# A change to a kernel

A Trainium2 kernel in Tile for eight cores. Each change is traced through the code before it is run; then its result is given, and at the end why.

## The inputs

From the reference program:

~~~python
D_MODEL = 1024
BATCH = 1
SEQ = 512
DEPTH = 2
N_ATTN_HEADS = 8
HEAD_DIM = 64
ATTN_WIDTH = N_ATTN_HEADS * HEAD_DIM
LRU_WIDTH = D_MODEL // 2
LRU_BLOCKS = 8
LRU_BLOCK = LRU_WIDTH // LRU_BLOCKS
LRU_CONV = 4
LRU_C = 8.0
CONV_WIDTH = D_MODEL // 2
CONV_KERNEL = 31
MOBA_BLOCK = 256
MOBA_TOPK = 3
MOBA_QCHUNK = 64
IDX_HEADS = 8
IDX_DIM = 64
DSA_TOPK_MAX = 256
DSA_QCHUNK = 128
REL_BUCKETS = 32
REL_MAX_EXACT = REL_BUCKETS // 2
REL_MAX_DIST = 128
D_FF = 2816
EPS = 1e-6
NEG = -1e30
EVEN_SPLITS = (LRU_WIDTH, LRU_WIDTH, ATTN_WIDTH, ATTN_WIDTH, ATTN_WIDTH)
ODD_SPLITS = (2 * CONV_WIDTH, ATTN_WIDTH, ATTN_WIDTH, ATTN_WIDTH, IDX_HEADS * IDX_DIM, IDX_DIM, IDX_HEADS)
kernel_name = 'hybrid_rglru_moba_conformer_dsa_macaron'
~~~

The reference program's inputs, by name, type and shape, before any split over the cores:

~~~text
x: bfloat16 [1, 512, 1024]
rel_bias: bfloat16 [32, 8]
ffn1_norm: bfloat16 [2, 1024]
ffn1_w_gate: bfloat16 [2, 1024, 2816]
ffn1_w_up: bfloat16 [2, 1024, 2816]
ffn1_w_down: bfloat16 [2, 2816, 1024]
mix_norm: bfloat16 [2, 1024]
ffn2_norm: bfloat16 [2, 1024]
ffn2_w_gate: bfloat16 [2, 1024, 2816]
ffn2_w_up: bfloat16 [2, 1024, 2816]
ffn2_w_down: bfloat16 [2, 2816, 1024]
ev_w_in: bfloat16 [1, 1024, 2560]
ev_conv_w: bfloat16 [1, 4, 512]
ev_conv_b: bfloat16 [1, 512]
ev_ra_w: bfloat16 [1, 8, 64, 64]
ev_ra_b: bfloat16 [1, 512]
ev_ix_w: bfloat16 [1, 8, 64, 64]
ev_ix_b: bfloat16 [1, 512]
ev_lambda: bfloat16 [1, 512]
ev_q_norm: bfloat16 [1, 64]
ev_k_norm: bfloat16 [1, 64]
ev_w_out: bfloat16 [1, 1024, 1024]
od_w_in: bfloat16 [1, 1024, 3144]
od_dw_w: bfloat16 [1, 31, 512]
od_dw_b: bfloat16 [1, 512]
od_ln_g: bfloat16 [1, 512]
od_ln_b: bfloat16 [1, 512]
od_q_norm: bfloat16 [1, 64]
od_k_norm: bfloat16 [1, 64]
od_w_out: bfloat16 [1, 1024, 1024]
~~~

## The kernel

This version passes the check below. Parts that the changes do not touch are left out, as marked.

~~~python
import math
import numpy as np
import concourse.bass as bass
from concourse import mybir
dt = mybir.dt
Act = mybir.ActivationFunctionType
Alu = mybir.AluOpType
AX = mybir.AxisListType
GROUPS = [list(range(8))]
EIGHT = ("core_a", "core_b", "hbm")
EPS = 1e-6
NEG = -1e30
SEQ = 512
NCH = 2
N = SEQ // NCH
NB = N // 128
NT = N // 8
HG = 128 // NT
NG = 8 // HG
FB = [(0, 128), (128, 128), (256, 96)]
RS = 256.0
# ... lines 22 to 37 left out
def kernel(tc, ins, outs):
    nc = tc.nc
    V, S, G, PE, SY = nc.vector, nc.scalar, nc.gpsimd, nc.tensor, nc.sync
    out = outs[0]
    f32, f16, bf = dt.float32, dt.float16, dt.bfloat16
    pid = nc.partition_id()
# ... lines 44 to 49 left out
    oh_t = nc.inline_tensor(oh.astype(ml_dtypes.bfloat16), "tbl_onehot")
# ... lines 51 to 58 left out
    tp_t = nc.inline_tensor(tp.reshape(8 * NCH * 2 * NT, 1), "tbl_pos")
# ... lines 60 to 70 left out
    mt_t = nc.inline_tensor(mt, "tbl_misc")
    es_t = nc.inline_tensor(es.reshape(8, NG * 128), "tbl_hsel")
    from contextlib import ExitStack
    with ExitStack() as ctx:
        wp = ctx.enter_context(tc.sbuf_pool(name="wp", bufs=1))
        sp = ctx.enter_context(tc.sbuf_pool(name="sp", bufs=1))
# ... lines 77 to 80 left out
        pd = ctx.enter_context(tc.psum_pool(name="pd", bufs=2))
        ps_ = ctx.enter_context(tc.psum_pool(name="ps", bufs=2))
        def t32(shape, d=f32):
            return p32.tile(shape, d, name="t32")
        def tb(shape, d=f32):
            return ts.tile(shape, d, name="tb", bufs=3)
        def t16(shape, d=f16):
            return p16.tile(shape, d, name="t16")
# ... lines 89 to 91 left out
            return pd.tile([128, 512], f32, name="dn")
        def smps():
            return ps_.tile([128, 512], f32, name="sm")
        xo = [sp.tile([NT, 1024], bf, name="xo%d" % c) for c in range(NCH)]
        eyef = wp.tile([128, 128], f32, name="eyef")
        gst = wp.tile([48, 128], bf, name="gst")
        xr8 = ins["x"][0].rearrange("(a r p) f -> a (r p) f", r=8, p=16)
        for c in range(NCH):
            SY.dma_start(out=xo[c][:], in_=xr8[c * NB:(c + 1) * NB, bass.ds(pid * 16, 16), :])
        S.dma_start(out=eyef[:], in_=eye_t[:, :])
# ... lines 102 to 191 stand in the diff
        gT16 = wp.tile([128, 48], f32, name="gT16")
        vT = wp.tile([128, 64], f32, name="vT")
        T = wp.tile([128, 512], bf, name="T")
        dwd = wp.tile([128, 16, 64], f16, name="dwd")
        cmask = [wp.tile([2 * NT, 256], bf, name="cmask%d" % c) for c in range(NCH)]
        cl = wp.tile([64, 4], f32, name="cl")
        nb = wp.tile([64, 2], f32, name="nb")
        ncl = wp.tile([64, 2], f32, name="ncl")
        qg = {nm: wp.tile([128, 1], f32, name="qg" + nm) for nm in ("evqk", "odqk")}
        xT = [wp.tile([128, 8, NT], f32, name="xT%d" % c) for c in range(NCH)]
        def lnexp_set():
            S.preload_act_table_set("natural_log_exp_and_others")
        def tanh_set():
            S.preload_act_table_set("exp_and_others")
        def gcol(which, layer, t=None):
            o = which * 16 + layer * 8
            return (t or gT16)[:, o:o + 8]
        def vcol(nm, lo=0, hi=64, off=0):
            return vT[lo:hi, row[nm] + off:row[nm] + off + 1]
        def newton(o, i, P, F, lo=0, scale=1.0, eps=EPS):
            x = ts.tile([128, F], f32, name="nwx")[lo:lo + P, :]
            t = ts.tile([128, F], f32, name="nwt")[lo:lo + P, :]
            V.tensor_scalar(out=x, in0=i, scalar1=scale, scalar2=eps, op0=Alu.mult, op1=Alu.add)
            ti = t.bitcast(dt.int32)
            V.tensor_scalar(out=ti, in0=x.bitcast(dt.int32), scalar1=1, scalar2=None, op0=Alu.arith_shift_right)
            V.tensor_scalar(out=o.bitcast(dt.int32), in0=ti, scalar1=-1.0, scalar2=float(0x5f3759df), op0=Alu.mult, op1=Alu.add)
            for _ in range(2):
# ... lines 219 to 224 stand in the diff
                for o, i, kind, pat in sends:
                    inc += cc.remote_dma_broadcast_einops(o, i, remote_sem=cc.sems[0], **{kind: pat})
                cc.wait_inc(cc.sems[0], inc, acquire=[dst])
        class St:
            pass
        st = [St() for _ in range(NCH)]
# ... lines 231 to 233 left out
        def rview(t, lo=0, hi=128):
            return t[lo:hi].rearrange("q r (a p) -> q a r p", p=16)
        def tok(ap):
            return ap.rearrange("q (a r p) -> q a r p", a=NB, p=16)
        progs = [[] for _ in range(NCH)]
        def seg(c, name, fn, pe=0.0, dve=0.0, lat=0.3, need=()):
# ... lines 240 to 245 stand in the diff
            V.tensor_copy(eyeh[:], eyef[:])
            p = smps()
            PE.matmul(p[:, 0:48], gst[:], eyeb[0:48, 0:48], start=True, stop=True)
            V.tensor_copy(gT[:], p[:, 0:48])
            V.tensor_scalar(out=gT16[:], in0=p[:, 0:48], scalar1=1.0 / 16, scalar2=None, op0=Alu.mult)
        def setup1():
            p = smps()
            PE.matmul(p[:, 0:64], vst[:], eyeb[0:64, 0:64], start=True, stop=True)
            V.tensor_copy(vT[:], p[:, 0:64])
            for nm in qg:
                V.tensor_copy(qg[nm][:], vT[:, row[nm]:row[nm] + 1])
                V.tensor_scalar(out=qg[nm][0:64, :], in0=qg[nm][0:64, :], scalar1=0.125, scalar2=None, op0=Alu.mult)
            lam = vcol("lam")
# ... lines 259 to 265 left out
            V.tensor_scalar(out=nb[:], in0=vT[0:64, row["rab"]:row["rab"] + 2], scalar1=0.5, scalar2=None, op0=Alu.mult)
# ... lines 267 to 285 left out
                G.tensor_scalar(out=dwd[:, j, :], in0=dbl, scalar1=vT[:, row["dw"] + j:row["dw"] + j + 1], scalar2=None, op0=Alu.mult)
        def x0(c):
# ... lines 288 to 291 left out
        def send_h(c, g, hl):
            s = st[c]
            x = xT[c]
            s.own = sp.tile([128, 2, 8, NT], f16, name="own%d" % c)
            s.hT = sp.tile([128, 8, 2, 8, NT], f16, name="hT%d" % c)
            gb = g.unsqueeze(2).to_broadcast([128, 8, NT])
            if hl:
                xg = t32([128, 8, NT])
                V.tensor_tensor(out=xg[:], in0=x[:], in1=gb, op=Alu.mult)
                S.activation(s.own[:, 0], xg[:], Act.Copy)
                V.tensor_tensor(out=s.own[:, 1], in0=xg[:], in1=s.own[:, 0], op=Alu.subtract)
                coll("h%d" % c, s.hT[:], [(s.hT[:].rearrange("p r l k t -> p r (l k t)"), s.own[:].rearrange("p l k t -> p (l k t)"), "repeat", "R p f -> S p R f")])
            else:
                V.tensor_tensor(out=s.own[:, 0], in0=x[:], in1=gb, op=Alu.mult)
# ... lines 306 to 319 stand in the diff
            s = st[c]
            wg, wu, wd = W[key]
            o, m = FB[mb]
            npass = 2 if first else 1
            if mb == 0:
                s.ah = sp.tile([128, 3, N], f16, name="ah%d" % c)
                if first:
                    s.al = sp.tile([128, 3, N], f16, name="al%d" % c)
            p = mmps()
            for j, wt in enumerate((wg, wu)):
                for kb in range(8):
                    for ip in range(npass):
                        PE.matmul(p[0:m, j * N:(j + 1) * N], wt[:, kb, o:o + m], hview(s.hT, ip, kb), start=(kb == 0 and ip == 0), stop=(kb == 7 and ip == npass - 1))
            pg, pu = p[0:m, 0:N], p[0:m, N:2 * N]
# ... lines 334 to 347 stand in the diff
            nl = 2 if first else 1
            part = sp.tile([128, 8, 2, 4, NT], f16, name="part%s%d" % ("" if hf == 0 else "b", c))
            rcv = sp.tile([128, 8, 2, 4, NT], f16, name="rcv%s%d" % ("A" if hf == 0 else "B", c))
            if hf == 0:
                s.rcv = []
            s.rcv.append(rcv)
            for pr in range(2):
                p = dnps()
                for f2 in range(2):
                    fb = hf * 4 + pr * 2 + f2
# ... lines 358 to 363 left out
                dst = part[:, :, 0, pr * 2:pr * 2 + 2, :].rearrange("q r f (a p) -> q (f a) r p", p=16)
# ... lines 365 to 373 left out
        def ffn_red(c, hf, first):
            s = st[c]
            nl = 2 if first else 1
            F = 4 * NT
            p = smps()
            for r in range(8):
                for l in range(nl):
                    PE.matmul(p[:, 0:F], eyeh[:], s.rcv[hf][:, r, l].rearrange("p k t -> p (k t)"), start=(r == 0 and l == 0), stop=(r == 7 and l == nl - 1))
            xf = xT[c][:, hf * 4:hf * 4 + 4, :]
            pv = p[:, 0:F].rearrange("q (k t) -> q k t", k=4)
            t = t32([128, 4, NT])
            V.scalar_tensor_tensor(out=t[:], in0=pv, scalar=0.5, in1=s.r[:].unsqueeze(1).to_broadcast([128, 4, NT]), op0=Alu.mult, op1=Alu.mult)
            V.tensor_tensor(out=xf, in0=t[:], in1=xf, op=Alu.add)
        def add_ffn(c, key, first, nxt):
# ... lines 388 to 394 stand in the diff
                seg(c, P + "r%d" % hf, lambda c=c, hf=hf: ffn_red(c, hf, first), pe=0.5 * k, dve=0.4, lat=0.2, need=(P + "d%d" % hf,))
            if nxt:
# ... lines 397 to 403 stand in the diff
            for kb in range(8):
                for ip in range(2):
                    PE.matmul(p[:, 0:N], w[:, kb, 0:128], hview(s.hT, ip, kb), start=(kb == 0 and ip == 0), stop=(kb == 7 and ip == 1))
            s.qkr = t32([128, N])
# ... lines 408 to 420 stand in the diff
                V.tensor_copy(rx[:].rearrange("p (h d) -> p h d", h=2), s.rq[:, 2 * b:2 * b + 2].unsqueeze(2).to_broadcast([128, 2, 64]))
                s.rx.append(rx)
        def qk_fin(c, gname, KA, KL):
            s = st[c]
            p = smps()
            for b in range(NB):
# ... lines 427 to 442 stand in the diff
            for kb in range(8):
                PE.matmul(p[0:64, 0:N], w[:, kb, o:o + 64], hview(s.hT, 0, kb), start=(kb == 0), stop=(kb == 7))
            s.vt = t16([64, N])
            V.tensor_tensor(out=tok(s.vt[:]), in0=tok(p[0:64, 0:N]), in1=rview(s.rT, 0, 64), op=Alu.mult)
        def v_tr(c, VV):
            s = st[c]
            p = smps()
            for a in range(NB):
                PE.matmul(p[:, a * 64:(a + 1) * 64], s.vt[:, a * 128:(a + 1) * 128], eyeh[0:64, 0:64], start=True, stop=True)
            S.activation(VV[:, c * NB:(c + 1) * NB, :].rearrange("p a d -> p (a d)"), p[:, 0:NB * 64], Act.Copy)
        def att_l(c, a, KA, KL, masked):
# ... lines 454 to 465 left out
            P = t16([128, 512])
# ... lines 467 to 471 left out
        def att_t(c, a):
# ... lines 473 to 475 left out
            P, D = s.att[a]
# ... lines 477 to 479 left out
            PT = t16([128, 512])
            h = max(128, kw // 2 // 128 * 128)
            V.tensor_copy(PT[:, 0:h], pt[:, 0:h])
            if kw > h:
                S.activation(PT[:, h:kw], pt[:, h:kw], Act.Copy)
            s.att[a] = PT
        def att_o(c, a, VV):
            s = st[c]
            i = c * NB + a
            po = smps()
# ... lines 490 to 499 stand in the diff
            w = W[key]
            for fb in range(8):
                for r in range(8):
                    PE.matmul(p[:, fb * NT:(fb + 1) * NT], w[:, r, fb * 128:(fb + 1) * 128], s.yr[:, r, :], start=(r == 0), stop=(r == 7))
            xf = xT[c][:].rearrange("p k t -> p (k t)")
            V.tensor_tensor(out=xf, in0=p[:, 0:8 * NT], in1=xf, op=Alu.add)
        m0 = St()
        def m0_init():
            m0.KA = sp.tile([128, 512], f16, name="KA")
            m0.KL = sp.tile([128, 512], f16, name="KL")
            V.memset(m0.KL[64:128, :], 0.0)
            m0.VV = sp.tile([128, 4, 64], f16, name="VV")
            m0.xrp = sp.tile([64, 3 + 512], f32, name="isc0")
            V.memset(m0.xrp[:, 0:3], 0.0)
            m0.H = sp.tile([128, 512], f32, name="isc1")
        def m0_xg(c):
# ... lines 516 to 521 stand in the diff
                PE.matmul(p[:, 0:N], w[:, kb, 192:320], hview(s.hT, 0, kb), start=(kb == 0), stop=(kb == 7))
            V.tensor_tensor(out=tok(m0.xrp[:, 3 + c * N:3 + (c + 1) * N]), in0=tok(p[0:64, 0:N]), in1=rview(s.rT, 0, 64), op=Alu.mult)
            s.ga = t32([128, N])
            V.tensor_tensor(out=tok(s.ga[64:128, :]), in0=tok(p[64:128, 0:N]), in1=rview(s.rT, 64, 128), op=Alu.mult)
        def m0_conv(c):
            s = st[c]
            xc = t32([64, N])
            xrp = m0.xrp
            V.tensor_scalar(out=xc[:], in0=xrp[:, c * N:c * N + N], scalar1=vcol("cw"), scalar2=vcol("cb"), op0=Alu.mult, op1=Alu.add)
            for k in range(1, 4):
                V.scalar_tensor_tensor(out=xc[:], in0=xrp[:, c * N + k:c * N + k + N], scalar=vcol("cw", off=k), in1=xc[:], op0=Alu.mult, op1=Alu.add)
            s.xc = xc
            s.xh = t16([64, N])
            S.activation(s.xh[:], xc[:], Act.Copy)
        def m0_lg(c):
            s = st[c]
            p = mmps()
# ... lines 539 to 565 stand in the diff
            H = m0.H
            V.scalar_tensor_tensor(out=s.li[:], in0=s.li[:], scalar=0.5, in1=s.th[:], op0=Alu.mult, op1=Alu.mult)
            V.tensor_tensor_scan(out=H[0:64, cs], data0=s.la[:], data1=s.li[:], initial=(0.0 if c == 0 else H[0:64, c * N - 1:c * N]), op0=Alu.mult, op1=Alu.add)
            S.activation(H[64:128, cs], H[0:64, cs], Act.Copy, scale=0.5)
            V.tensor_tensor(out=s.y[64:128].rearrange("q r (a p) -> q a r p", p=16), in0=tok(H[64:128, cs]), in1=tok(s.ga[64:128, :]), op=Alu.mult)
        def add_m0(c):
            P = "m0."
# ... lines 573 to 592 stand in the diff
            m1.KA = sp.tile([128, 512], f16, name="KA")
            m1.KL = sp.tile([128, 512], f16, name="KL")
            V.memset(m1.KL[64:128, :], 0.0)
            m1.VV = sp.tile([128, 4, 64], f16, name="VV")
            m1.KI = sp.tile([128, 512], f16, name="KI")
            m1.KIL = sp.tile([128, 512], f16, name="KIL")
            V.memset(m1.KIL[64:128, :], 0.0)
            m1.cp = sp.tile([128, 30 + 512], f16, name="cp")
            V.memset(m1.cp[:, 0:30], 0.0)
        def m1_qi(c):
            s = st[c]
# ... lines 604 to 640 left out
        def m1_ki(c):
            s = st[c]
            wq = W["odqi"]
            cs = slice(c * N, (c + 1) * N)
# ... lines 645 to 664 left out
        def m1_isc(c):
            s = st[c]
            kh = (c + 1) * N // 2
            pi = dnps()
# ... lines 669 to 671 left out
            s.isc = sp.tile([2 * NT, 256], f32, name="isc%d" % c)
# ... lines 673 to 684 left out
        def m1_mask(c):
# ... lines 686 to 693 left out
            mk = t16([2 * NT, 256], bf)
            V.tensor_scalar(out=mk[:, 0:kh], in0=s.isc[:, 0:kh], scalar1=thr[:], scalar2=NEG, op0=Alu.is_lt, op1=Alu.mult)
            s.MK = sp.tile([128, NB, 512], bf, name="MK%d" % c)
            coll("y%d" % c, s.MK[:], [(s.MK[:, a, h * kh:(h + 1) * kh], mk[h * NT + a * 16:h * NT + (a + 1) * 16, 0:kh], "repeat", "R p k -> S (R p) k") for a in range(NB) for h in range(2)])
        def m1_cg(c):
            s = st[c]
            w = W["od"]
            p = mmps()
            for kb in range(8):
                PE.matmul(p[:, 0:N], w[:, kb, 128:256], hview(s.hT, 0, kb), start=(kb == 0), stop=(kb == 7))
# ... lines 704 to 711 stand in the diff
        def m1_dw(c):
            s = st[c]
            cp = m1.cp
# ... lines 715 to 720 left out
            for a in range(NB):
                S.activation(s.y[64:128, :, a * 16:(a + 1) * 16], p[0:64, a * 128:(a + 1) * 128].rearrange("q (r p) -> q r p", p=16), Act.Identity, bias=vcol("dwb"))
        def m1_ln1(c):
            s = st[c]
            p = smps()
            for r in range(8):
                PE.matmul(p[64:128, 0:NT], onesb[64:128, 0:64], s.yc[64:128, r, :], start=(r == 0), stop=(r == 7))
            s.mu = ts.tile([128, 2, NT], f32, name="mu")
            V.tensor_scalar(out=s.mu[64:128, 0, :], in0=p[64:128, 0:NT], scalar1=2.0 * RS, scalar2=None, op0=Alu.mult)
            s.cen = t32([128, 8, NT])
            V.tensor_tensor(out=s.cen[64:128], in0=s.yc[64:128], in1=s.mu[64:128, 0, :].unsqueeze(1).to_broadcast([64, 8, NT]), op=Alu.subtract)
            s.c2 = t16([128, 8, NT], bf)
            S.activation(s.c2[64:128], s.cen[64:128], Act.Square)
        def m1_ln2(c):
            s = st[c]
# ... lines 736 to 759 stand in the diff
            seg(c, P + "qi", lambda: m1_qi(c), pe=2.2, dve=0.9, lat=0.3, need=("m1.h0",))
            seg(c, P + "wi", lambda: m1_wi(c), pe=0.5, dve=0.4, lat=0.2)
            seg(c, P + "wi2", lambda: m1_wi2(c), pe=0.2, dve=0.4, lat=0.2, need=(P + "wi",))
            seg(c, P + "ki", lambda: m1_ki(c), pe=1.9, dve=1.0, lat=0.6, need=("m1.h",))
            for g in range(NG):
                seg(c, P + "s%d" % g, lambda g=g: m1_score(c, g), pe=0.25 * (c + 1), lat=0.7, need=(P + "ki", P + "qi"))
            seg(c, P + "isc", lambda: m1_isc(c), pe=1.0 * (c + 1), dve=0.4 * (c + 1), lat=0.2, need=(P + "s%d" % (NG - 1), P + "wi2"))
# ... lines 767 to 780 stand in the diff
                if it % 2 == 1 and other:
                    n_, f_, a_, b_, l_, d_ = other.pop(0)
                    seg(c, n_, f_, a_, b_, l_, d_)
            seg(c, P + "mask", lambda: m1_mask(c), dve=1.4, lat=1.6, need=(P + "top15",))
            for n_, f_, a_, b_, l_, d_ in other:
                seg(c, n_, f_, a_, b_, l_, d_)
            for a in range(NB):
                seg(c, P + "l%d" % a, lambda a=a: att_l(c, a, m1.KA, m1.KL, True), pe=0.15 * 4 * (c * NB + a + 1) / 2, dve=0.8, lat=0.8, need=(P + "fin", P + "mask"))
            for a in range(NB):
                seg(c, P + "t%d" % a, lambda a=a: att_t(c, a), pe=0.3, dve=0.4, lat=0.4, need=(P + "l%d" % a, P + "vt"))
            for a in range(NB):
# ... lines 792 to 815 left out
        for c in range(NCH):
            add_ffn(c, "f10", True, ("m0", (1, 0), True, "f10.r1"))
            if c == 0:
                seg(0, "s2", lambda: (setup2(), m0_init()), pe=0.5, dve=1.5)
            add_m0(c)
            add_ffn(c, "f20", False, ("f11", (0, 1), False, "f20.r1"))
            add_ffn(c, "f11", False, ("m1", (1, 1), True, "f11.r1"))
            if c == 0:
                seg(0, "m1i", m1_init, dve=0.5)
            add_m1(c)
            add_ffn(c, "f21", False, None)
            seg(c, "out", lambda c=c: outp(c), pe=1.8, dve=0.6, need=("f21.r1",))
        order = []
# ... lines 829 to 835 stand in the diff
            for c in range(NCH):
                if ptr[c] >= len(progs[c]):
                    continue
                name, fn, pe, dve, lat, need = progs[c][ptr[c]]
                if (c, name) in FORCE and FORCE[(c, name)] not in done:
                    continue
                if c > 0 and name.startswith(("m0.", "m1.")) and not name.endswith((".h", ".h0")) and (0, name) not in done:
                    continue
                t = max([ready[c][n] for n in need] or [0.0])
                if pe > 0:
# ... lines 846 to 852 stand in the diff
            if pe > 0:
                pe_free = t + pe
# ... lines 855 to 858 left out
            ready[c][name] = e + lat
            done.add((c, name))
            ptr[c] += 1
            order.append((c, name, fn, t))
        E = mybir.EngineType
# ... lines 864 to 866 stand in the diff
~~~

## The check

Each version is built for the chip and then run in the instruction-level simulator with its race detector on. The run must end, and the outputs must be finite and agree with the reference within bounds. A version can fail by a data race, a semaphore race, a deadlock, NaN or inf, wrong values, a read of memory that it has not written, or a refusal by the build. The simulator fills memory that was never written with NaN and refuses most reads of bytes that still belong to an earlier tile. Tile gives a tile its slot at its first write; tiles of one tag take their slots in the order in which the code first writes them, while other ready work may be reordered; a deadlock over slots is found when the kernel is built.

## Change 1, to the kernel above

~~~diff
--- before.py
+++ after.py
@@ -102,90 +102,98 @@
         for j, nm in enumerate(("ffn1_norm", "mix_norm", "ffn2_norm")):
             S.dma_start(out=gst[j * 16:(j + 1) * 16, :], in_=ins[nm][:, :].rearrange("l (k p) -> (l k) p", p=128))
         W = {}
-        def load_ffn(key, pre, layer, tag):
+        def dma(dst, src):
+            V.memset(dst[0:1] if len(dst.shape) == 2 else dst[0:1, 0:1], 0.0)
+            SY.dma_start(out=dst, in_=src)
+        def load_up(key, pre, layer, tag, gate=True):
             wg = wp.tile([128, 8, 352], bf, name="wg" + tag)
             wu = wp.tile([128, 8, 352], bf, name="wu" + tag)
+            W[key] = [wg, wu, None]
+            for t, nm in ((wg, "_w_gate"), (wu, "_w_up")):
+                (dma if gate else SY.dma_start)(t[:], ins[pre + nm][layer].rearrange("(k p) f -> p k f", p=128))
+        def load_down(key, pre, layer, tag):
             wd = wp.tile([128, 3, 1024], bf, name="wd" + tag)
-            SY.dma_start(out=wg[:], in_=ins[pre + "_w_gate"][layer].rearrange("(k p) f -> p k f", p=128))
-            SY.dma_start(out=wu[:], in_=ins[pre + "_w_up"][layer].rearrange("(k p) f -> p k f", p=128))
             d = ins[pre + "_w_down"][layer]
-            SY.dma_start(out=wd[:, 0:2, :], in_=d[0:256, :].rearrange("(k p) f -> p k f", p=128))
-            SY.dma_start(out=wd[0:96, 2, :], in_=d[256:352, :])
-            W[key] = (wg, wu, wd)
+            dma(wd[:, 0:2, :], d[0:256, :].rearrange("(k p) f -> p k f", p=128))
+            dma(wd[0:96, 2, :], d[256:352, :])
+            W[key][2] = wd
         def load_cols(key, src, segs, dyn):
-            t = wp.tile([128, 8, sum(n for _, n in segs)], bf, name="wc" + key)
-            o = 0
-            for s0, n in segs:
+            if key not in W:
+                W[key] = wp.tile([128, 8, sum(n for _, _, n in segs)], bf, name="wc" + key)
+            t = W[key]
+            for o, s0, n in segs:
                 sl = src[:, bass.ds(pid * 64 + s0, n)] if dyn else src[:, s0:s0 + n]
-                SY.dma_start(out=t[:, :, o:o + n], in_=sl.rearrange("(k p) f -> p k f", p=128))
-                o += n
-            W[key] = t
-        def load_wout(key, src):
-            t = wp.tile([128, 8, 1024], bf, name="wo")
-            SY.dma_start(out=t[0:64, :, :], in_=src[512:1024, :].rearrange("(r p) f -> p r f", p=64))
-            SY.dma_start(out=t[64:128, :, :], in_=src[0:512, :].rearrange("(r p) f -> p r f", p=64))
-            W[key] = t
-        load_ffn("f10", "ffn1", 0, "A")
+                dma(t[:, :, o:o + n], sl.rearrange("(k p) f -> p k f", p=128))
+        def load_wout(key, src, hf):
+            if key not in W:
+                W[key] = wp.tile([128, 8, 1024], bf, name="wo")
+            t = W[key]
+            if hf == 0:
+                dma(t[0:64, :, :], src[512:1024, :].rearrange("(r p) f -> p r f", p=64))
+            else:
+                dma(t[64:128, :, :], src[0:512, :].rearrange("(r p) f -> p r f", p=64))
+        load_up("f10", "ffn1", 0, "A", gate=False)
         vst = wp.tile([64, 128], bf, name="vst")
         V.memset(vst[:], 0.0)
-        row = {}
-        nrow = 0
-        def vrow(nm, eng, lo=None, hi=None):
-            nonlocal nrow
-            if lo is not None:
-                eng.dma_start(out=vst[nrow:nrow + 1, 0:64], in_=lo)
-            if hi is not None:
-                eng.dma_start(out=vst[nrow:nrow + 1, 64:128], in_=hi)
+        row, nrow = {}, 0
+        for nm, n in (("evqk", 1), ("rab", 1), ("ixb", 1), ("lam", 1), ("cb", 1), ("cw", 4), ("odqk", 1), ("dwb", 1), ("dw", 16), ("lng", 8), ("lnb", 8)):
             row[nm] = nrow
-            nrow += 1
-        vrow("evqk", G, ins["ev_q_norm"][:, :], ins["ev_k_norm"][:, :])
-        vrow("rab", G, ins["ev_ra_b"][:, :])
-        vrow("ixb", G, ins["ev_ix_b"][:, :])
-        vrow("lam", G, ins["ev_lambda"][:, :])
-        vrow("cb", G, ins["ev_conv_b"][:, :])
-        row["cw"] = nrow
-        G.dma_start(out=vst[nrow:nrow + 4, 0:64], in_=ins["ev_conv_w"][0, :, :])
-        nrow += 4
-        vrow("odqk", S, ins["od_q_norm"][:, :], ins["od_k_norm"][:, :])
-        vrow("dwb", S, ins["od_dw_b"][:, :])
-        row["dw"] = nrow
-        S.dma_start(out=vst[nrow:nrow + 15, :], in_=ins["od_dw_w"][0, 0:30, :].rearrange("(j e) c -> j (e c)", e=2))
-        S.dma_start(out=vst[nrow + 15:nrow + 16, 0:64], in_=ins["od_dw_w"][0, 30:31, :])
-        nrow += 16
-        row["lng"] = nrow
-        S.dma_start(out=vst[nrow:nrow + 8, 64:128], in_=ins["od_ln_g"][0, :].rearrange("(r c) -> r c", c=64))
-        nrow += 8
-        row["lnb"] = nrow
-        S.dma_start(out=vst[nrow:nrow + 8, 64:128], in_=ins["od_ln_b"][0, :].rearrange("(r c) -> r c", c=64))
-        nrow += 8
+            nrow += n
         ohs = wp.tile([33, 640], bf, name="ohs")
-        G.dma_start(out=ohs[:], in_=oh_t[:, :])
         rbv = wp.tile([33, 1], bf, name="rbv")
         V.memset(rbv[32:33, :], NEG)
-        G.dma_start(out=rbv[0:32, :], in_=ins["rel_bias"][:, :])
         misc = wp.tile([128, 2 + NT + 64], f32, name="misc")
-        G.dma_start(out=misc[:], in_=mt_t[:, :])
         bones, irep, dbl = misc[:, 0:2], misc[:, 2:2 + NT], misc[:, 2 + NT:]
         hsel = wp.tile([8, NG, 128], f32, name="hsel")
-        G.dma_start(out=hsel[:].rearrange("p g h -> p (g h)"), in_=es_t[:, :])
-        pos = []
-        for c in range(NCH):
-            t = wp.tile([2 * NT, 1], f32, name="pos%d" % c)
-            G.dma_start(out=t[:], in_=tp_t[bass.ds(pid * (NCH * 2 * NT) + c * 2 * NT, 2 * NT), :])
-            pos.append(t)
-        load_cols("ev", ins["ev_w_in"][0], [(1024, 64), (1536, 64), (2048, 64), (512, 64), (0, 64)], True)
+        pos = [wp.tile([2 * NT, 1], f32, name="pos%d" % c) for c in range(NCH)]
         lw = wp.tile([64, 128], bf, name="lw")
-        SY.dma_start(out=lw[:, 0:64], in_=ins["ev_ra_w"][0, 0])
-        SY.dma_start(out=lw[:, 64:128], in_=ins["ev_ix_w"][0, 0])
-        load_wout("evo", ins["ev_w_out"][0])
-        load_ffn("f20", "ffn2", 0, "B")
-        load_cols("od", ins["od_w_in"][0], [(1024, 64), (1536, 64), (0, 64), (512, 64), (2048, 64)], True)
-        load_cols("odqi", ins["od_w_in"][0], [(2560, 512), (3072, 72)], False)
-        load_ffn("f11", "ffn1", 1, "A")
-        load_wout("odo", ins["od_w_out"][0])
-        load_ffn("f21", "ffn2", 1, "B")
+        def load_small():
+            def r1(nm, src, lo):
+                n, w = src.shape
+                SY.dma_start(out=vst[row[nm]:row[nm] + n, lo:lo + w], in_=src)
+            dma(vst[row["evqk"]:row["evqk"] + 1, 0:64], ins["ev_q_norm"][:, :])
+            r1("evqk", ins["ev_k_norm"][:, :], 64)
+            r1("rab", ins["ev_ra_b"][:, :], 0)
+            r1("ixb", ins["ev_ix_b"][:, :], 0)
+            r1("lam", ins["ev_lambda"][:, :], 0)
+            r1("cb", ins["ev_conv_b"][:, :], 0)
+            r1("cw", ins["ev_conv_w"][0, :, :], 0)
+            r1("odqk", ins["od_q_norm"][:, :], 0)
+            r1("odqk", ins["od_k_norm"][:, :], 64)
+            r1("dwb", ins["od_dw_b"][:, :], 0)
+            SY.dma_start(out=vst[row["dw"]:row["dw"] + 15, :], in_=ins["od_dw_w"][0, 0:30, :].rearrange("(j e) c -> j (e c)", e=2))
+            SY.dma_start(out=vst[row["dw"] + 15:row["dw"] + 16, 0:64], in_=ins["od_dw_w"][0, 30:31, :])
+            r1("lng", ins["od_ln_g"][0, :].rearrange("(r c) -> r c", c=64), 64)
+            r1("lnb", ins["od_ln_b"][0, :].rearrange("(r c) -> r c", c=64), 64)
+        def load_tabs():
+            SY.dma_start(out=ohs[:], in_=oh_t[:, :])
+            SY.dma_start(out=rbv[0:32, :], in_=ins["rel_bias"][:, :])
+            SY.dma_start(out=misc[:], in_=mt_t[:, :])
+            SY.dma_start(out=hsel[:].rearrange("p g h -> p (g h)"), in_=es_t[:, :])
+            for c in range(NCH):
+                SY.dma_start(out=pos[c][:], in_=tp_t[bass.ds(pid * (NCH * 2 * NT) + c * 2 * NT, 2 * NT), :])
+            SY.dma_start(out=lw[:, 0:64], in_=ins["ev_ra_w"][0, 0])
+            SY.dma_start(out=lw[:, 64:128], in_=ins["ev_ix_w"][0, 0])
+        evw, odw = ins["ev_w_in"][0], ins["od_w_in"][0]
+        GATE = {
+            (1, "f10.h"): [lambda: load_down("f10", "ffn1", 0, "A"), load_small],
+            (0, "f10.u2"): [load_tabs, lambda: load_cols("ev", evw, [(0, 1024, 64), (64, 1536, 64), (192, 512, 64), (256, 0, 64), (128, 2048, 64)], True)],
+            (1, "f10.u0"): [lambda: load_wout("evo", ins["ev_w_out"][0], 0)],
+            (1, "f10.u2"): [lambda: load_wout("evo", ins["ev_w_out"][0], 1)],
+            (0, "m0.xg"): [lambda: load_up("f20", "ffn2", 0, "B")],
+            (0, "m0.fin"): [lambda: load_down("f20", "ffn2", 0, "B")],
+            (0, "m0.t0"): [lambda: load_cols("od", odw, [(0, 1024, 64), (64, 1536, 64), (128, 0, 64), (192, 512, 64), (256, 2048, 64)], True)],
+            (1, "m0.xg"): [lambda: load_cols("odqi", odw, [(0, 2560, 512), (512, 3072, 72)], False)],
+            (1, "m0.fin"): [lambda: load_up("f11", "ffn1", 1, "A")],
+            (1, "m0.t0"): [lambda: load_down("f11", "ffn1", 1, "A")],
+            (1, "f20.u0"): [lambda: load_wout("odo", ins["od_w_out"][0], 0)],
+            (1, "f20.u2"): [lambda: load_wout("odo", ins["od_w_out"][0], 1)],
+            (1, "f11.u2"): [lambda: load_up("f21", "ffn2", 1, "B"), lambda: load_down("f21", "ffn2", 1, "B")],
+        }
         onesb = wp.tile([128, 128], bf, name="onesb")
         onesf = wp.tile([128, 128], f32, name="onesf")
+        epsA = wp.tile([128, 1], f32, name="epsA")
+        epsB = wp.tile([128, 1], f32, name="epsB")
         eyeb = wp.tile([128, 128], bf, name="eyeb")
         eyeh = wp.tile([128, 128], f16, name="eyeh")
         gT = wp.tile([128, 48], f32, name="gT")
@@ -219,6 +227,13 @@
                 V.tensor_tensor(out=t, in0=o, in1=o, op=Alu.mult)
                 V.scalar_tensor_tensor(out=t, in0=t, scalar=-0.5, in1=x, op0=Alu.mult, op1=Alu.mult)
                 V.scalar_tensor_tensor(out=o, in0=t, scalar=1.5, in1=o, op0=Alu.add, op1=Alu.mult)
+        def rsq(o, i, scale=1.0, eps=0):
+            S.activation(o, i, Act.Ln, scale=scale, bias=eps)
+            S.activation(o, o, Act.Exp, scale=-0.5)
+        def sigmoid(o, clamped):
+            S.activation(o, clamped, Act.Exp, scale=-1.0)
+            S.activation(o, o, Act.Ln, bias=1.0)
+            S.activation(o, o, Act.Exp, scale=-1.0)
         def coll(stream, dst, sends):
             with tc.collective(replica_groups=GROUPS, shared_outs=[dst], sems=1, stream=stream) as cc:
                 inc = 0
@@ -240,6 +255,8 @@
             progs[c].append((name, fn, pe, dve, lat, tuple(need)))
         def setup0():
             V.memset(onesf[:], 1.0 / 1024.0 / RS)
+            V.memset(epsA[:], EPS)
+            V.memset(epsB[:], EPS / RS)
             V.memset(onesb[:], 1.0 / 1024.0 / RS)
             tanh_set()
             V.tensor_copy(eyeb[:], eyef[:])
@@ -306,14 +323,17 @@
                 coll("h%d" % c, s.hT[:], [(s.hT[:, :, 0].rearrange("p r k t -> p r (k t)"), s.own[:, 0].rearrange("p k t -> p (k t)"), "repeat", "R p f -> S p R f")])
             s.nsq = t32([128, 8, NT]) if hl else t16([128, 8, NT], bf)
             S.activation(s.nsq[:], x[:], Act.Square)
-        def send_r(c, hl):
+        def send_r(c, hl, fast):
             s = st[c]
             p = smps()
             ones = onesf if hl else onesb
             for fb in range(8):
                 PE.matmul(p[:, 0:NT], ones[:], s.nsq[:, fb, :], start=(fb == 0), stop=(fb == 7))
             s.r = sp.tile([128, NT], f32, name="rown%d" % c)
-            newton(s.r[:], p[:, 0:NT], 128, NT, eps=EPS / RS)
+            if fast:
+                rsq(s.r[:], p[:, 0:NT], eps=epsB[:])
+            else:
+                newton(s.r[:], p[:, 0:NT], 128, NT, eps=EPS / RS)
             s.rT = sp.tile([128, 8, NT], f32, name="rT%d" % c)
             coll("r%d" % c, s.rT[:], [(s.rT[:], s.r[:], "repeat", "R p t -> S p R t")])
         def ffn_up(c, key, mb, first):
@@ -334,14 +354,17 @@
             gg = t32([128, N])
             sg = t32([128, N])
             V.tensor_tensor(out=tok(gg[0:m, :]), in0=tok(pg), in1=rview(s.rT, 0, m), op=Alu.mult)
-            S.activation(sg[0:m, :], gg[0:m, :], Act.Tanh, scale=0.5)
-            V.scalar_tensor_tensor(out=sg[0:m, :], in0=sg[0:m, :], scalar=1.0, in1=gg[0:m, :], op0=Alu.add, op1=Alu.mult)
             if first:
+                S.activation(sg[0:m, :], gg[0:m, :], Act.Tanh, scale=0.5)
+                V.scalar_tensor_tensor(out=sg[0:m, :], in0=sg[0:m, :], scalar=1.0, in1=gg[0:m, :], op0=Alu.add, op1=Alu.mult)
                 V.scalar_tensor_tensor(out=sg[0:m, :], in0=sg[0:m, :], scalar=0.5, in1=pu, op0=Alu.mult, op1=Alu.mult)
                 S.activation(s.ah[0:m, mb, :], sg[0:m, :], Act.Copy)
                 V.tensor_tensor(out=s.al[0:m, mb, :], in0=sg[0:m, :], in1=s.ah[0:m, mb, :], op=Alu.subtract)
             else:
-                V.scalar_tensor_tensor(out=s.ah[0:m, mb, :], in0=sg[0:m, :], scalar=0.5, in1=pu, op0=Alu.mult, op1=Alu.mult)
+                V.tensor_scalar(out=sg[0:m, :], in0=gg[0:m, :], scalar1=-43.0, scalar2=None, op0=Alu.max)
+                sigmoid(sg[0:m, :], sg[0:m, :])
+                V.tensor_tensor(out=gg[0:m, :], in0=gg[0:m, :], in1=pu, op=Alu.mult)
+                V.tensor_tensor(out=s.ah[0:m, mb, :], in0=sg[0:m, :], in1=gg[0:m, :], op=Alu.mult)
         def ffn_down(c, key, hf, first):
             s = st[c]
             wg, wu, wd = W[key]
@@ -388,7 +411,7 @@
             k = 2 if first else 1
             P = key + "."
             for mb in range(3):
-                seg(c, P + "u%d" % mb, lambda c=c, mb=mb: ffn_up(c, key, mb, first), pe=1.8 * k, dve=1.1 * k, lat=0.6, need=(P + "h",) if mb == 0 else ())
+                seg(c, P + "u%d" % mb, lambda c=c, mb=mb: ffn_up(c, key, mb, first), pe=1.8 * k, dve=1.1 * k, lat=0.6 if first else 1.6, need=(P + "h",) if mb == 0 else ())
             for hf in range(2):
                 seg(c, P + "d%d" % hf, lambda c=c, hf=hf: ffn_down(c, key, hf, first), pe=1.4 * k, dve=0.6 * (k - 1), lat=3.0, need=(P + "u2",))
             for hf in range(2):
@@ -397,7 +420,7 @@
                 add_norm(c, *nxt)
         def add_norm(c, nkey, g, hl, prev):
             seg(c, nkey + ".h0", lambda c=c: send_h(c, gcol(*g), hl), dve=0.9 if hl else 0.4, lat=0.4, need=(prev,))
-            seg(c, nkey + ".h", lambda c=c: send_r(c, hl), pe=1.0 if hl else 0.4, dve=2.1, lat=1.0, need=(nkey + ".h0",))
+            seg(c, nkey + ".h", lambda c=c: send_r(c, hl, nkey not in ("f10", "m0")), pe=1.0 if hl else 0.4, dve=2.1 if nkey in ("f10", "m0") else 0.0, lat=1.2, need=(nkey + ".h0",))
         def qk_proj(c, w):
             s = st[c]
             p = mmps()
@@ -408,13 +431,16 @@
             V.tensor_tensor(out=tok(s.qkr[:]), in0=tok(p[:, 0:N]), in1=rview(s.rT), op=Alu.mult)
             s.q2 = t32([128, N])
             S.activation(s.q2[:], s.qkr[:], Act.Square)
-        def qk_stat(c):
+        def qk_stat(c, fast):
             s = st[c]
             p = smps()
             for b in range(NB):
                 PE.matmul(p[:, 2 * b:2 * b + 2], s.q2[:, b * 128:(b + 1) * 128], bones, start=True, stop=True)
             s.rq = ts.tile([128, 2 * NB], f32, name="rq")
-            newton(s.rq[:], p[:, 0:2 * NB], 128, 2 * NB)
+            if fast:
+                rsq(s.rq[:], p[:, 0:2 * NB], eps=epsA[:])
+            else:
+                newton(s.rq[:], p[:, 0:2 * NB], 128, 2 * NB)
             s.rx = []
             for b in range(NB):
                 rx = ts.tile([128, 128], f32, name="rx")
@@ -427,16 +453,13 @@
                 PE.matmul(p[:, b * 128:(b + 1) * 128], s.rx[b][:], eyef[:], start=True, stop=True)
             qn = t32([128, N])
             V.scalar_tensor_tensor(out=qn[:], in0=s.qkr[:], scalar=qg[gname][:], in1=p[:, 0:N], op0=Alu.mult, op1=Alu.mult)
-            hi, lo = t16([128, N]), t16([128, N])
-            S.activation(hi[:], qn[:], Act.Copy)
-            V.tensor_tensor(out=lo[:], in0=qn[:], in1=hi[:], op=Alu.subtract)
             s.QA = t16([128, N])
             cs = slice(c * N, (c + 1) * N)
-            V.tensor_copy(s.QA[0:64, :], hi[0:64, :])
-            V.tensor_copy(KA[0:64, cs], hi[64:128, :])
-            V.tensor_copy(KA[64:128, cs], hi[64:128, :])
-            V.tensor_copy(s.QA[64:128, :], lo[0:64, :])
-            V.tensor_copy(KL[0:64, cs], lo[64:128, :])
+            S.activation(KA[64:128, cs], qn[64:128, :], Act.Copy)
+            S.activation(s.QA[0:64, :], qn[0:64, :], Act.Copy)
+            V.tensor_copy(KA[0:64, cs], qn[64:128, :])
+            V.tensor_tensor(out=KL[0:64, cs], in0=qn[64:128, :], in1=KA[64:128, cs], op=Alu.subtract)
+            V.tensor_tensor(out=s.QA[64:128, :], in0=qn[0:64, :], in1=s.QA[0:64, :], op=Alu.subtract)
         def v_proj(c, w, o):
             s = st[c]
             p = mmps()
@@ -490,10 +513,10 @@
             for kb in range(i + 1):
                 PE.matmul(po[0:64, 0:128], VV[:, kb, :], s.att[a][:, kb * 128:(kb + 1) * 128], start=(kb == 0), stop=(kb == i))
             S.activation(s.y[0:64, :, a * 16:(a + 1) * 16], po[0:64, 0:128].rearrange("q (r p) -> q r p", p=16), Act.Copy)
-        def send_y(c):
-            s = st[c]
-            s.yr = sp.tile([128, 8, NT], f16, name="yr%d" % c)
-            coll("y%d" % c, s.yr[:], [(s.yr[:], s.y[:], "rearrange", "R p S t -> S p R t")])
+        def send_part(c, lo, hi, stream, late=False):
+            s = st[c]
+            dst = s.yc if late else s.yr
+            coll(stream, dst[lo:hi], [(dst[lo:hi], s.y[lo:hi], "rearrange", "R p S t -> S p R t")])
         def mix_out(c, key):
             s = st[c]
             p = smps()
@@ -516,6 +539,7 @@
             s = st[c]
             w = W["ev"]
             s.y = sp.tile([128, 8, NT], f16, name="y%d" % c)
+            s.yr = sp.tile([128, 8, NT], f16, name="yr%d" % c)
             s.att = {}
             p = mmps()
             for kb in range(8):
@@ -539,27 +563,28 @@
             PE.matmul(p[0:64, 0:N], lw[:, 0:64], s.xh[:], start=True, stop=True)
             PE.matmul(p[0:64, N:2 * N], lw[:, 64:128], s.xh[:], start=True, stop=True)
             s.la, s.li, s.th = t32([64, N]), t32([64, N]), t32([64, N])
+            s.gx = t32([128, N])
+            S.activation(s.gx[64:128, :], s.ga[64:128, :], Act.Square)
+            tanh_set()
             S.activation(s.la[:], p[0:64, 0:N], Act.Tanh, scale=0.5, bias=nb[:, 0:1])
+            S.activation(s.th[:], s.la[:], Act.Tanh, scale=ncl[:, 1:2], bias=ncl[:, 1:2])
             S.activation(s.li[:], p[0:64, N:2 * N], Act.Tanh, scale=0.5, bias=nb[:, 1:2])
-            S.activation(s.th[:], s.la[:], Act.Tanh, scale=ncl[:, 1:2], bias=ncl[:, 1:2])
+            C1 = math.sqrt(2.0 / math.pi)
+            V.tensor_scalar(out=s.gx[64:128, :], in0=s.gx[64:128, :], scalar1=0.044715 * C1, scalar2=C1, op0=Alu.mult, op1=Alu.add)
+            V.tensor_tensor(out=s.gx[64:128, :], in0=s.ga[64:128, :], in1=s.gx[64:128, :], op=Alu.mult)
+            S.activation(s.gx[64:128, :], s.gx[64:128, :], Act.Tanh)
             S.activation(s.la[:], s.la[:], Act.Exp, scale=ncl[:, 0:1], bias=ncl[:, 0:1])
-            gx = t32([128, N])
-            S.activation(gx[64:128, :], s.ga[64:128, :], Act.Square)
             V.scalar_tensor_tensor(out=s.li[:], in0=s.li[:], scalar=1.0, in1=s.xc[:], op0=Alu.add, op1=Alu.mult)
+        def m0_ln(c):
+            s = st[c]
             t2 = t32([64, N])
-            V.tensor_scalar(out=t2[:], in0=s.th[:], scalar1=1.0, scalar2=None, op0=Alu.add)
-            V.reciprocal(t2[:], t2[:])
-            V.scalar_tensor_tensor(out=s.th[:], in0=s.th[:], scalar=2.0, in1=t2[:], op0=Alu.mult, op1=Alu.mult)
-            V.tensor_scalar(out=s.th[:], in0=s.th[:], scalar1=1e-18, scalar2=None, op0=Alu.max)
-            C1 = math.sqrt(2.0 / math.pi)
-            V.tensor_scalar(out=gx[64:128, :], in0=gx[64:128, :], scalar1=0.044715 * C1, scalar2=C1, op0=Alu.mult, op1=Alu.add)
-            V.tensor_tensor(out=gx[64:128, :], in0=s.ga[64:128, :], in1=gx[64:128, :], op=Alu.mult)
-            S.activation(gx[64:128, :], gx[64:128, :], Act.Tanh)
+            V.tensor_scalar(out=t2[:], in0=s.th[:], scalar1=2.0, scalar2=1e-18, op0=Alu.mult, op1=Alu.max)
             lnexp_set()
-            S.activation(s.th[:], s.th[:], Act.Ln)
+            S.activation(s.th[:], s.th[:], Act.Ln, bias=1.0)
+            S.activation(t2[:], t2[:], Act.Ln)
+            V.tensor_tensor(out=s.th[:], in0=t2[:], in1=s.th[:], op=Alu.subtract)
             S.activation(s.th[:], s.th[:], Act.Exp, scale=0.5)
-            tanh_set()
-            V.scalar_tensor_tensor(out=s.ga[64:128, :], in0=gx[64:128, :], scalar=1.0, in1=s.ga[64:128, :], op0=Alu.add, op1=Alu.mult)
+            V.scalar_tensor_tensor(out=s.ga[64:128, :], in0=s.gx[64:128, :], scalar=1.0, in1=s.ga[64:128, :], op0=Alu.add, op1=Alu.mult)
         def m0_scan(c):
             s = st[c]
             cs = slice(c * N, (c + 1) * N)
@@ -573,20 +598,22 @@
             KA, KL, VV = lambda: m0.KA, lambda: m0.KL, lambda: m0.VV
             seg(c, P + "qk", lambda: qk_proj(c, W["ev"]), pe=2.0, dve=0.4, lat=0.5, need=("m0.h",))
             seg(c, P + "xg", lambda: m0_xg(c), pe=1.0, dve=0.8, lat=0.2)
-            seg(c, P + "st", lambda: qk_stat(c), pe=0.2, dve=2.2, lat=0.2, need=(P + "qk",))
+            seg(c, P + "st", lambda: qk_stat(c, False), pe=0.2, dve=2.2, lat=0.2, need=(P + "qk",))
+            seg(c, P + "cv", lambda: m0_conv(c), dve=1.8, lat=0.4, need=(P + "xg",))
             seg(c, P + "v", lambda: v_proj(c, W["ev"], 128), pe=1.0, dve=0.4, lat=0.2)
-            seg(c, P + "cv", lambda: m0_conv(c), dve=1.5, lat=0.4, need=(P + "xg",))
+            seg(c, P + "lg", lambda: m0_lg(c), pe=0.3, dve=1.0, lat=1.5, need=(P + "cv",))
             seg(c, P + "fin", lambda: qk_fin(c, "evqk", m0.KA, m0.KL), pe=0.5, dve=1.4, lat=0.3, need=(P + "st",))
             seg(c, P + "vt", lambda: v_tr(c, m0.VV), pe=0.1, lat=0.4, need=(P + "v",))
             for a in range(NB):
                 seg(c, P + "l%d" % a, lambda a=a: att_l(c, a, m0.KA, m0.KL, False), pe=0.15 * 3 * (c * NB + a + 1) / 2, dve=0.8, lat=0.8, need=(P + "fin",))
-            seg(c, P + "lg", lambda: m0_lg(c), pe=0.3, dve=3.0, lat=3.0, need=(P + "cv",))
+            seg(c, P + "ln", lambda: m0_ln(c), dve=0.8, lat=1.6, need=(P + "lg",))
             for a in range(NB):
                 seg(c, P + "t%d" % a, lambda a=a: att_t(c, a), pe=0.3, dve=0.4, lat=0.4, need=(P + "l%d" % a, P + "vt"))
+            seg(c, P + "sc", lambda: m0_scan(c), dve=1.6, lat=2.0, need=(P + "ln",))
             for a in range(NB):
                 seg(c, P + "o%d" % a, lambda a=a: att_o(c, a, m0.VV), pe=0.2, lat=0.4, need=(P + "t%d" % a,))
-            seg(c, P + "sc", lambda: (m0_scan(c), send_y(c)), dve=1.6, lat=2.0, need=(P + "lg",))
-            seg(c, P + "out", lambda: mix_out(c, "evo"), pe=2.2, dve=0.4, lat=0.2, need=(P + "sc", P + "o%d" % (NB - 1)))
+            seg(c, P + "sy", lambda: send_part(c, 0, 128, "y%d" % c), lat=2.0, need=(P + "sc", P + "o%d" % (NB - 1),))
+            seg(c, P + "out", lambda: mix_out(c, "evo"), pe=2.2, dve=0.4, lat=0.2, need=(P + "sy",))
             add_norm(c, "f20", (2, 0), False, P + "out")
         m1 = St()
         def m1_init():
@@ -704,8 +731,8 @@
             cg = t32([128, N])
             V.tensor_tensor(out=tok(cg[:]), in0=tok(p[:, 0:N]), in1=rview(s.rT), op=Alu.mult)
             sgm = t32([64, N])
-            S.activation(sgm[:], cg[64:128, :], Act.Tanh, scale=0.5)
-            V.tensor_scalar(out=sgm[:], in0=sgm[:], scalar1=0.5, scalar2=0.5, op0=Alu.mult, op1=Alu.add)
+            V.tensor_scalar(out=sgm[:], in0=cg[64:128, :], scalar1=-43.0, scalar2=None, op0=Alu.max)
+            sigmoid(sgm[:], sgm[:])
             cp = m1.cp
             V.tensor_tensor(out=cp[0:64, 30 + c * N:30 + (c + 1) * N], in0=cg[0:64, :], in1=sgm[:], op=Alu.mult)
             S.activation(cp[64:128, 29 + c * N:29 + (c + 1) * N], cp[0:64, 30 + c * N:30 + (c + 1) * N], Act.Copy)
@@ -736,24 +763,20 @@
             p = smps()
             for r in range(8):
                 PE.matmul(p[64:128, 0:NT], onesb[64:128, 0:64], s.c2[64:128, r, :], start=(r == 0), stop=(r == 7))
-            newton(s.mu[64:128, 1, :], p[64:128, 0:NT], 64, NT, lo=64, scale=2.0 * RS)
+            rsq(s.mu[64:128, 1, :], p[64:128, 0:NT], scale=2.0 * RS, eps=epsA[64:128, :])
             cen = s.cen
             V.tensor_tensor(out=cen[64:128], in0=cen[64:128], in1=s.mu[64:128, 1, :].unsqueeze(1).to_broadcast([64, 8, NT]), op=Alu.mult)
             for nm, op in (("lng", Alu.mult), ("lnb", Alu.add)):
                 V.tensor_tensor(out=cen[64:128], in0=cen[64:128], in1=vT[64:128, row[nm]:row[nm] + 8].unsqueeze(2).to_broadcast([64, 8, NT]), op=op)
             sg = t32([128, 8, NT])
-            S.activation(sg[64:128], cen[64:128], Act.Tanh, scale=0.5)
-            V.scalar_tensor_tensor(out=sg[64:128], in0=sg[64:128], scalar=1.0, in1=cen[64:128], op0=Alu.add, op1=Alu.mult)
-            V.tensor_scalar(out=s.yr[64:128], in0=sg[64:128], scalar1=0.5, scalar2=None, op0=Alu.mult)
-        def send_part(c, lo, hi, stream):
-            s = st[c]
-            dst = s.yc if lo else s.yr
-            coll(stream, dst[lo:hi], [(dst[lo:hi], s.y[lo:hi], "rearrange", "R p S t -> S p R t")])
+            V.tensor_scalar(out=sg[64:128], in0=cen[64:128], scalar1=-43.0, scalar2=None, op0=Alu.max)
+            sigmoid(sg[64:128], sg[64:128])
+            V.tensor_tensor(out=s.yr[64:128], in0=sg[64:128], in1=cen[64:128], op=Alu.mult)
         def m1_yc(c):
             s = st[c]
             s.yr = sp.tile([128, 8, NT], f16, name="yr%d" % c)
             s.yc = sp.tile([128, 8, NT], f16, name="yc%d" % c)
-            send_part(c, 64, 128, "r%d" % c)
+            send_part(c, 64, 128, "r%d" % c, True)
         def add_m1(c):
             P = "m1."
             w = lambda: W["od"]
@@ -767,14 +790,14 @@
             other = [
                 (P + "qk", lambda: qk_proj(c, w()), 2.0, 0.4, 0.5, ()),
                 (P + "cg", lambda: m1_cg(c), 1.0, 1.0, 0.6, ()),
-                (P + "st", lambda: qk_stat(c), 0.2, 2.2, 0.2, (P + "qk",)),
+                (P + "st", lambda: qk_stat(c, True), 0.2, 0.3, 1.0, (P + "qk",)),
                 (P + "v", lambda: v_proj(c, w(), 256), 1.0, 0.4, 0.2, ()),
                 (P + "dw", lambda: m1_dw(c), 2.0, 0.0, 0.6, (P + "cg",)),
                 (P + "fin", lambda: qk_fin(c, "odqk", m1.KA, m1.KL), 0.5, 1.4, 0.3, (P + "st",)),
                 (P + "yc", lambda: m1_yc(c), 0.0, 0.0, 1.8, (P + "dw",)),
                 (P + "vt", lambda: v_tr(c, m1.VV), 0.1, 0.0, 0.4, (P + "v",)),
                 (P + "ln1", lambda: m1_ln1(c), 0.3, 0.5, 0.4, (P + "yc",)),
-                (P + "ln2", lambda: m1_ln2(c), 0.3, 4.0, 0.4, (P + "ln1",)),
+                (P + "ln2", lambda: m1_ln2(c), 0.3, 1.8, 1.6, (P + "ln1",)),
             ]
             for it in range(16):
                 seg(c, P + "top%d" % it, lambda it=it: m1_top(c, it), dve=0.35 * (c + 1) + 0.2, lat=0.1, need=(P + "isc",) if it == 0 else (P + "top%d" % (it - 1),))
@@ -829,7 +852,7 @@
         ptr = [0] * NCH
         ready = [dict() for _ in range(NCH)]
         pe_free = dve_free = 0.0
-        FORCE = {(0, "f10.d0"): (1, "s1"), (1, "x0"): (0, "s0")}
+        FORCE = {(0, "s2"): (1, "s1"), (0, "f10.u0"): (1, "f10.h"), (1, "x0"): (0, "s0")}
         done = set()
         while any(ptr[c] < len(progs[c]) for c in range(NCH)):
             best = None
@@ -846,7 +869,7 @@
                     t = max(t, pe_free)
                 if dve > 0 and pe == 0:
                     t = max(t, dve_free)
-                if best is None or t < best[0] - 1e-6:
+                if best is None or t < best[0] - 0.5:
                     best = (t, c)
             t, c = best
             name, fn, pe, dve, lat, need = progs[c][ptr[c]]
@@ -864,3 +887,6 @@
         with tc.manual_schedule(engines={E.PE, E.Activation, E.DVE}):
             for c, name, fn, t in order:
                 fn()
+                for ld in GATE.pop((c, name), ()):
+                    ld()
+            assert not GATE
~~~

### Trace

1. The hunks, in order:
- Loads: `load_ffn` splits into `load_up` and `load_down`. `dma` writes a one-partition `V.memset` before the SP DMA. `load_cols` takes explicit offsets, and `load_wout` takes a half. Rows of `vst`, the tables and `lw` move to SP inside `load_small` and `load_tabs`. `GATE` issues loads after named segments. New tiles are `epsA` and `epsB`.
- Helpers: `rsq` and `sigmoid` through Ln and Exp; `setup0` fills the eps tiles.
- `send_r`, `qk_stat`: a `fast` flag. `ffn_up`: sigmoid when not `first`. `qk_fin`: `hi` and `lo` removed.
- `send_y` becomes `send_part(..., late)`; `s.yr` is created in `m0_xg`.
- `m0_lg` is split into `m0_lg` and `m0_ln`, with `s.gx` kept between; segments are reordered and `sy` is new.
- `m1_cg` and `m1_ln2` use sigmoid and `rsq`. `FORCE` and the tie threshold change; the last loop runs `GATE`.

2. Row numbers of `vst`: evqk 0, rab 1, ixb 2, lam 3, cb 4, cw 5 to 8, odqk 9, dwb 10, dw 11 to 26, lng 27 to 34, lnb 35 to 42. The old sequence of `nrow` increments gives the same numbers. The readers `row["rab"]:row["rab"] + 2` and `row["dw"] + j` still find rab with ixb, and 16 dw rows.

3. Column offsets. Old `ev` order was 1024, 1536, 2048, 512, 0, at 0, 64, 128, 192, 256. The new triples place 2048 at 128, 512 at 192 and 0 at 256, whatever the issue order. `od` has 0 at 128, 512 at 192 and 2048 at 256, as before. `odqi` has 512 columns at 0 and 72 at 512. The widths sum to 320, 320 and 584, so the layouts agree.

4. Does the memset clobber loaded bytes? In `dma` the memset comes before its DMA and covers only bytes that this DMA writes: `dst[0:1, 0:1]` of a 3-D view, or `dst[0:1]` of `wd[0:96, 2, :]`. The overlap makes a tracked write-after-write. The second `wo` half starts at partition 64 and the first covers 0 to 63. In `load_small` the memset touches row 0, columns 0 to 63, which the next DMA rewrites; the other rows depend only on the earlier `V.memset(vst[:], 0.0)`. No byte is left zero by mistake.

5. Is each load traced before its first reader? `f10` up is loaded at the start. `f10` down comes after (1, f10.h), and `FORCE` holds (0, f10.u0) until then, so `ffn_down` unpacks a real tile. In `ffn_up`, `wd` may be None but is not used. `ev` and the tables follow (0, f10.u2); s2 of chunk 0 and m0.qk are later in its list, and chunk 1's `m0.*` work waits for chunk 0's. `f20` is loaded at (0, m0.xg) and (0, m0.fin). `od` is loaded at (0, m0.t0), before (0, m1).

6. Keys loaded on chunk 1 but read by chunk 0: `evo` at (1, f10.u0) and (1, f10.u2), read at (0, m0.out). Chunk 0 has a whole mixer with latencies before that, and (0, s2) also waits for (1, s1). Chunk 1 is chosen whenever its time is more than 0.5 earlier, so its f10 fits in those gaps. `f11` at (1, m0.fin) and (1, m0.t0) precedes (0, f11.u0) by chunk 0's t, o, sy, out and all of f20. `odqi`, `odo` and `f21` have similar distance. The order is computed rather than forced, so this rests on the costs.

7. Where s1 stands in chunk 1's list is left out. It reads `vst`, so it must follow (1, f10.h). Which tables the hidden lines of `setup1` and `setup2` read is also left out; `dwd` reads `dbl`, which comes from `load_tabs`. The printed part of `setup1` reads `vst` only.

8. Slots reused in `wp`, `bufs=1`. `f11` takes tag A at (1, m0.fin): chunk 1's f10.u is earlier in its list, and chunk 0's precedes because (0, m0.fin) must be done. wdA at (1, m0.t0) likewise follows all f10.d. `odo` takes `wo` after (1, f20.u0), later than both m0.out. `f21` takes tag B after (1, f11.u2): chunk 1's f20 is past, and chunk 0 is normally ahead. The V memset then waits only on work traced earlier, so no cycle forms.

9. `t32` slots: `qkr`, `ga`, `xc`, `la`, `li`, `th` and the new `s.gx` can now live together, because lg precedes fin. Could that exceed the pool and deadlock? The buffer count is in omitted lines. `xc` ends at lg, `qkr` at fin, `gx` at ln, and `hi`/`lo` are gone from `t16`. This stays open.

10. `qk_fin`: `KL[0:64]` takes `qn[64:128]` and `KA[64:128]`, both starting at partition 64. `QA[64:128]` takes `qn[0:64]` and `QA[0:64]`, both at 0. The Trainium skill's page on VectorE warns of two SBUF inputs in different quadrants; neither instruction has them. KA keeps the high part in both halves, KL the low part in the first, QA high then low: the same contents as before.

11. Numbers. `sigmoid` computes exp(-ln(1+exp(-x))). The clamp at -43 gives exp(43), about 4.7e18, finite in fp32; a large x gives ln(1) = 0 and result 1. Old FFN: 0.5(tanh(x/2)+1)·x·u equals the new sg·gg·u. `gg` is multiplied by `pu` after the max has read it, on the same engine with tracking; one PSUM input is used. `m0_ln`: ln(max(2·th,1e-18)) − ln(1+th), then exp of half, equals the square root of 2·th/(1+th). `t2` reads `th` before the in-place Ln. `th` is not negative by design of its argument, and 1+th stays positive.

12. `rsq` scales: `send_r` uses EPS/RS as newton did, `qk_stat` EPS, `m1_ln2` scale 2·RS with `epsA[64:128, :]`. The eps tiles are written in s0 under those names. The Trainium skill's ScalarE page says that scale and bias may be immediates or per-partition operands, so `bias=1.0` is legal there. The same page warns that a function outside the active set gives wrong output, but normally a load is placed before each activation that needs one; Tanh in the second chunk's lg also has `tanh_set()`.

13. `send_part`: m0 sends 0 to 128 into `yr`, after sc and o1 by `sy`'s need. m1 passes True for `yc`; a default call writes `yr`, as the old `lo` test did for lo = 0. `mix_out` waits for `sy`. The collective still names its destination and waits `inc`.

14. `assert not GATE`: the printed keys f10.u0, f10.u2, m0.xg, m0.fin, m0.t0, f20.u0, f20.u2 and f11.u2 exist; f10.h comes from hidden calls. Eps tiles add little space.

15. No printed line fails. The riskiest new access is the read of late-loaded weights, closed by the segment needs, `FORCE` and the tracked DMA writes. The remaining doubt is `t32` pressure and the hidden place of s1, which would give D, or F or G. A pass is expected.

Verdict before the run: it passes the check (chance of passing: 73 in 100).

### Result

The version passed the check.

## Why change 1 passed

A near version deadlocked:

~~~text
concourse.bass_interp.DeadlockException: Deadlock detected!
Tile wo_1368 (needed by I-1369, InstMemset from kernel.py::106) is waiting for a slot of tag 'wo' (without tag= or offset=, a tile's tag is its name) of pool 'wp' (bufs=1); all of that tag's slots are held by wo_509.
Tile dn_1433 (needed by I-1434, InstMatmult from kernel.py::384) is waiting for a slot of tag 'dn' (without tag= or offset=, a tile's tag is its name) of pool 'pd' (bufs=2); all of that tag's slots are held by dn_1411, dn_1419.
If the tiles on a line above must be live at the same time, raise bufs= for their tag or give some of them another tag.
[cut]
~~~

From that version to this one:

~~~diff
--- before.py
+++ after.py
@@ -187,7 +187,7 @@
             (1, "m0.fin"): [lambda: load_up("f11", "ffn1", 1, "A")],
             (1, "m0.t0"): [lambda: load_down("f11", "ffn1", 1, "A")],
-            (0, "f20.u2"): [lambda: load_wout("odo", ins["od_w_out"][0], 0)],
+            (1, "f20.u0"): [lambda: load_wout("odo", ins["od_w_out"][0], 0)],
             (1, "f20.u2"): [lambda: load_wout("odo", ins["od_w_out"][0], 1)],
-            (0, "m1.isc"): [lambda: load_up("f21", "ffn2", 1, "B"), lambda: load_down("f21", "ffn2", 1, "B")],
+            (1, "f11.u2"): [lambda: load_up("f21", "ffn2", 1, "B"), lambda: load_down("f21", "ffn2", 1, "B")],
         }
         onesb = wp.tile([128, 128], bf, name="onesb")
@@ -362,5 +362,5 @@
                 V.tensor_tensor(out=s.al[0:m, mb, :], in0=sg[0:m, :], in1=s.ah[0:m, mb, :], op=Alu.subtract)
             else:
-                V.tensor_scalar(out=sg[0:m, :], in0=gg[0:m, :], scalar1=-80.0, scalar2=None, op0=Alu.max)
+                V.tensor_scalar(out=sg[0:m, :], in0=gg[0:m, :], scalar1=-43.0, scalar2=None, op0=Alu.max)
                 sigmoid(sg[0:m, :], sg[0:m, :])
                 V.tensor_tensor(out=gg[0:m, :], in0=gg[0:m, :], in1=pu, op=Alu.mult)
@@ -732,5 +732,5 @@
             V.tensor_tensor(out=tok(cg[:]), in0=tok(p[:, 0:N]), in1=rview(s.rT), op=Alu.mult)
             sgm = t32([64, N])
-            V.tensor_scalar(out=sgm[:], in0=cg[64:128, :], scalar1=-80.0, scalar2=None, op0=Alu.max)
+            V.tensor_scalar(out=sgm[:], in0=cg[64:128, :], scalar1=-43.0, scalar2=None, op0=Alu.max)
             sigmoid(sgm[:], sgm[:])
             cp = m1.cp
@@ -770,5 +770,5 @@
                 V.tensor_tensor(out=cen[64:128], in0=cen[64:128], in1=vT[64:128, row[nm]:row[nm] + 8].unsqueeze(2).to_broadcast([64, 8, NT]), op=op)
             sg = t32([128, 8, NT])
-            V.tensor_scalar(out=sg[64:128], in0=cen[64:128], scalar1=-80.0, scalar2=None, op0=Alu.max)
+            V.tensor_scalar(out=sg[64:128], in0=cen[64:128], scalar1=-43.0, scalar2=None, op0=Alu.max)
             sigmoid(sg[64:128], sg[64:128])
             V.tensor_tensor(out=s.yr[64:128], in0=sg[64:128], in1=cen[64:128], op=Alu.mult)
~~~

The weak place is the one `wo` slot: `wp` has `bufs=1`, and `evo` and `odo` share `name="wo"`. `dma` first-writes the new tile with `V.memset`, which must wait until every reader of `evo` is done. The last reader is `mix_out` of chunk 1, segment (1, "m0.out").

Here `load_wout("odo", ..., 0)` hangs on (1, "f20.u0"), later in chunk 1's own list than (1, "m0.out"). That segment in turn could only be picked after (0, "m0.out"), by `(0, name) not in done`. All reads of the `evo` tile are therefore issued before the memset.

The near version used (0, "f20.u2"), which has no such bond to chunk 1. Its message shows I-1369, the `InstMemset`, waiting on `wo_509`, and I-1434 waiting for a `dn` slot. `manual_schedule` keeps PE, Activation and DVE in the written order. So DVE stops at the memset, and PE stops at the matmul before it can reach chunk 1's `mix_out`. Likely the evacuations of `dn_1411` and `dn_1419` are held, directly or through Activation, by work behind the memset; those lines are left out.

The rule comes from the message and the code: where `manual_schedule` keeps the writing engine in the written order and the last reader needs work behind the write, a first write to a full tag must follow that reader in issue order. `f21` on tag B moved likewise; the printed message names no B tile. The clamps also went from -80 to -43, which changes values and no slot.

On a chip. No chip run of this version is shown, and a pass in the simulator leaves that open.

The trace in hindsight. Step 8 decided it: `wo` is taken "later than both m0.out". Step 15 is false where it calls the read of late-loaded weights closed by the segment needs and `FORCE`: neither orders the loads of `evo`, `odqi`, `f11`, `odo` and `f21`, keyed on chunk 1, before chunk 0's reads, as step 6 itself admits. Step 1 errs on `lw`, whose DMAs were on SP already. Its tag B clause, "chunk 0 is normally ahead", is a guess, since the order comes from costs. Step 6 rests on costs too, and steps 7 and 9 on left-out lines. Step 15 names late-loaded weights as the riskiest access, while the near version broke on slot release. The result settles the `t32` pressure of step 9, the place of s1 in step 7 and the load-before-read order of step 6. Recounted: `vst` rows end at 42, and exp(43) is about 4.7e18.

To carry over. When weight loads move into a hand-ordered program and their first write runs on an in-order compute engine, check for each one-slot tag that the last reader of the old tile, in every chunk, is issued before that write.
